# A change to a kernel

A Trainium2 kernel in Tile. Each change is traced through the code before it is run; then its result is given, and at the end why.

## The inputs

From the reference program:

~~~python
D_MODEL = 1024
BATCH = 1
SEQ = 1024
DEPTH = 1
GRID_W = 64
CTX_LEN = 256
D_SSD = D_MODEL
SSD_HEADDIM = 64
SSD_HEADS = D_SSD // SSD_HEADDIM
SSD_GROUPS = 4
SSD_HEADS_PER_GROUP = SSD_HEADS // SSD_GROUPS
SSD_STATE = 128
CONV_W = 5
CHUNK = 128
CONV_DIM = D_SSD + 2 * SSD_GROUPS * SSD_STATE
D_FOURIER = D_MODEL // 2
FOURIER_GROUPS = 4
FOURIER_CH = D_FOURIER // FOURIER_GROUPS
D_MIX = D_SSD + D_FOURIER
D_PROJ = D_SSD + CONV_DIM + 2 * SSD_HEADS + D_FOURIER
N_EXPERT_GROUPS = 4
EXPERTS_PER_GROUP = 8
N_EXPERTS = N_EXPERT_GROUPS * EXPERTS_PER_GROUP
TOP_K_INNER = 2
D_EXPERT = D_MODEL // 2
EXPERT_BLOCK = 128
EPS = 1e-6
kernel_name = 'hybrid_ssd_fourier_hmoe_dit_block'
_drawn_inputs = setup_inputs
def setup_inputs(seed: int = 0) -> dict:
    key = jax.random.key(seed)
    ks = jax.random.split(key, 26)
    f32 = jnp.float32
    def nrm(k, shape, scale):
        return jax.random.normal(k, shape, f32) * scale
    def gain(k, shape):
        return 1.0 + 0.05 * jax.random.normal(k, shape, f32)
    dt0 = jnp.exp(jax.random.uniform(ks[10], (DEPTH, 2, SSD_HEADS), f32,
                                     math.log(1e-3), math.log(1e-1)))
    dt_bias = dt0 + jnp.log(-jnp.expm1(-dt0))
    a_log = jnp.log(jax.random.uniform(ks[11], (DEPTH, 2, SSD_HEADS), f32, 1.0, 16.0))
    return {
        'x': nrm(ks[0], (BATCH, SEQ, D_MODEL), 1.0),
        'c': nrm(ks[1], (BATCH, D_MODEL), 1.0),
        'ctx': nrm(ks[2], (BATCH, CTX_LEN, D_MODEL), 1.0),
        'c_ctx': nrm(ks[3], (D_MODEL,), 1.0),
        'w_mod': nrm(ks[4], (DEPTH, D_MODEL, 6 * D_MODEL), D_MODEL ** -0.5),
        'b_mod': nrm(ks[5], (DEPTH, 6 * D_MODEL), 0.02),
        'norm1': gain(ks[6], (DEPTH, D_MODEL)),
        'w_in': nrm(ks[7], (DEPTH, D_MODEL, D_PROJ), D_MODEL ** -0.5),
        'conv_w': nrm(ks[8], (DEPTH, CONV_W, CONV_DIM), CONV_W ** -0.5),
        'conv_b': nrm(ks[9], (DEPTH, CONV_DIM), 0.02),
        'dt_bias': dt_bias,
        'a_log': a_log,
        'd_skip': gain(ks[12], (DEPTH, SSD_HEADS)),
        'ssd_norm': gain(ks[13], (DEPTH, D_SSD)),
        'w_four': nrm(ks[14], (DEPTH, FOURIER_GROUPS, FOURIER_CH, FOURIER_CH), FOURIER_CH ** -0.5),
        'w_out': nrm(ks[15], (DEPTH, D_MIX, D_MODEL), D_MIX ** -0.5),
        'norm2': gain(ks[16], (DEPTH, D_MODEL)),
        'w_rg': nrm(ks[17], (DEPTH, D_MODEL, N_EXPERT_GROUPS), D_MODEL ** -0.5),
        'b_rg': nrm(ks[18], (DEPTH, N_EXPERT_GROUPS), 0.01),
        'w_re': nrm(ks[19], (DEPTH, N_EXPERT_GROUPS, D_MODEL, EXPERTS_PER_GROUP), D_MODEL ** -0.5),
        'b_re': nrm(ks[20], (DEPTH, N_EXPERT_GROUPS, EXPERTS_PER_GROUP), 0.01),
        'w_eg': nrm(ks[21], (DEPTH, N_EXPERTS, D_MODEL, D_EXPERT), D_MODEL ** -0.5),
        'w_eu': nrm(ks[22], (DEPTH, N_EXPERTS, D_MODEL, D_EXPERT), D_MODEL ** -0.5),
        'w_ed': nrm(ks[23], (DEPTH, N_EXPERTS, D_EXPERT, D_MODEL), D_EXPERT ** -0.5),
        'final_norm': gain(ks[24], (D_MODEL,)),
    }
def setup_inputs(seed=0):
    import zlib
    import numpy as np
    out = dict(_drawn_inputs(seed))
    spreads = {}
    factors = {'d_skip': 5.047, 'b_rg': 3.161, 'b_re': 3.959}
    for name, (base, spread) in spreads.items():
        noise = np.random.default_rng([zlib.crc32(name.encode()), seed]).standard_normal(out[name].shape)
        drawn = base * np.exp(spread * noise) if base else spread * noise
        out[name] = jnp.asarray(drawn.astype(out[name].dtype))
    for name, factor in factors.items():
        out[name] = (out[name] * factor).astype(out[name].dtype)
    return out
~~~

## The kernel

This version passes the check below. Parts that the changes do not touch are left out, as marked.

~~~python
import itertools
from contextlib import ExitStack
import concourse.bass as bass
import concourse.tile as tile
from concourse import mybir
from concourse._compat import with_exitstack
F32 = mybir.dt.float32
F32R = mybir.dt.float32r
I32 = mybir.dt.int32
AF = mybir.ActivationFunctionType
ALU = mybir.AluOpType
AX = mybir.AxisListType
PSUM = bass.MemoryType.PSUM
DRAM = bass.MemoryType.DRAM
P = 128
D = 1024
KT = D // P
L = 1024
LC = 256
NQ = (L + LC) // P
NLAT = L // P
EPS = 1e-6
COL_XS, COL_B, COL_C, COL_DT, COL_F = 1024, 2048, 2560, 3072, 3104
# ... lines 24 to 31 stand in the diff
NRAW = 12
NPRE = (10, 12)
AHEAD = 2
NSPL = 4
# ... lines 36 to 38 left out
def block_kernel(ctx: ExitStack, tc: tile.TileContext, A):
    nc = tc.nc
    V, S, G, T = nc.vector, nc.scalar, nc.gpsimd, nc.tensor
    const = ctx.enter_context(tc.tile_pool(name="const", bufs=1))
    ps = ctx.enter_context(tc.tile_pool(name="ps", bufs=8, space=PSUM))
    dram = ctx.enter_context(tc.tile_pool(name="dram", bufs=1, space=DRAM))
# ... lines 45 to 47 left out
    def row_ap(ap, n, parts=P):
        return bass.AP(tensor=ap.tensor, offset=ap.offset, ap=[[0, parts], [1, n]])
    phase1 = ctx.enter_context(ExitStack())
    wctx = ctx.enter_context(ExitStack())
    stream = wctx.enter_context(tc.tile_pool(name="stream", bufs=2, side="right"))
    begin = ctx.enter_context(ExitStack())
    rows = begin.enter_context(tc.tile_pool(name="rows", bufs=1, side="right"))
    ident0 = rows.tile([P, P], F32, name="ident0")
    nc.scalar.dma_start(ident0, A["k_ident"])
# ... lines 57 to 61 left out
    rows_c = rows.tile([16, P], F32, name="rows_c")
    for i, nm in enumerate(("c", "c_ctx")):
        nc.scalar.dma_start(rows_c[8 * i:8 * i + 8, :],
                            bass.AP(tensor=A[nm].tensor, offset=A[nm].offset, ap=[[P, 8], [1, P]]))
    rows_a = rows.tile([P, P], F32, name="rows_a")
    r = 0
    for nm, n in (("norm1", 8), ("ssd_norm", 8), ("conv_b", 16), ("conv_w", 80), ("b_mod", 16)):
        src = A[nm]
# ... lines 70 to 72 left out
    cols = const.tile([P, 144], F32, name="cols")
# ... lines 74 to 92 left out
    neg_half = const.tile([P, 10], F32, name="neg_half")
    V.memset(neg_half, -0.5)
    ones = const.tile([P, P], F32, name="ones")
    V.memset(ones, 1.0)
    def rsqrt_mean(out, ssq, n, eps, pool):
        t = pool.tile([P, out.shape[1]], F32, name="rs_t", bufs=2)
        V.tensor_scalar(t, ssq, 1.0 / n, eps, op0=ALU.mult, op1=ALU.add)
        G.tensor_tensor(out, t, neg_half[:, : out.shape[1]], op=ALU.pow)
    nc.gpsimd.dma_start(sel4, A["k_sel4"])
    nc.gpsimd.dma_start(tri, A["k_tri"])
    dsk = const.tile([P, 8], F32, name="dsk")
    for j in range(2):
        nc.gpsimd.dma_start(dsk[64 * j:64 * j + 64, :],
                            bass.AP(tensor=A["d_skip"].tensor, offset=A["d_skip"].offset + j, ap=[[0, 64], [2, 8]]))
    x_in = A["x"][0]
    ctx_in = A["ctx"][0]
    w_mod = A["w_mod"][0]
    w_in = A["w_in"][0]
    main = phase1.enter_context(tc.tile_pool(name="main", bufs=1))
    amod = main.tile([P, 2, 8], F32, name="amod")
    bmod = main.tile([P, 2, 8], F32, name="bmod")
    h_hi = main.tile([P, KT, L], F32R, name="h_hi")
    h_lo = main.tile([P, KT, L], F32R, name="h_lo")
    four_d = dram.tile([4, P, L], F32, name="four_d")
    mod_d = dram.tile([4, D], F32, name="mod_d")
    H0_d = dram.tile([P, 4, 2, 256], F32, name="H0_d")
    order = [(c, P) for g in range(4) for c in (COL_XS + g * 256, COL_XS + g * 256 + P, COL_B + g * P)]
    order.append((COL_DT, 32))
# ... lines 121 to 123 left out
    for g in range(4):
        order += [(g * 256 + m * P, P) for m in range(2)]
        if g < 3:
            order += [(c, P) for c in group_cols(g + 1)]
# ... lines 128 to 138 stand in the diff
        lo = stream.tile([P, KT, P], F32R, name="w_lo")
        S.activation(hi[:, :, :n], raw[:, :, :n], AF.Copy)
        G.tensor_tensor(lo[:, :, :n], raw[:, :, :n], hi[:, :, :n].bitcast(F32), op=ALU.subtract)
        ready.append((col, hi, lo))
    def next_w(col):
        if not ready:
            load_w()
        c, hi, lo = ready.pop(0)
        assert c == col
# ... lines 148 to 159 left out
    def hb(ap):
        return ap[:, :, None].to_broadcast([P, ap.shape[1], 64])
# ... lines 162 to 188 left out
    MW = 256
    def mod_rows(wp, slices, bufs=2, lag=1):
        def finish(s, acc, bm, n2):
            r, cs = s * MW // D, s * MW % D
            pt = bank((1, MW))
            T.matmul(pt, ones[:, 0:1], acc, start=True, stop=True)
            mr = wp.tile([1, MW], F32, name="mr")
            V.tensor_add(mr, pt, bm)
            if r == 2:
                V.scalar_tensor_tensor(mr, mr, 1.0, n2, op0=ALU.add, op1=ALU.mult)
            stores.append((mod_d[r:r + 1, cs:cs + MW], mr))
        prev, stores = [], []
        for s in slices:
            r, cs = s * MW // D, s * MW % D
# ... lines 203 to 270 left out
        S.activation(dhi, pt, AF.Identity, bias=bmod[:, j, k:k + 1], scale=amod[:, j, k:k + 1])
# ... lines 272 to 279 left out
    def mod_cols(n):
# ... lines 281 to 289 left out
        for i in range(KT):
            c0 = 16 * n + 2 * i
# ... lines 292 to 339 left out
    def latent_h():
        for hf in range(2):
# ... lines 342 to 345 left out
            for k in range(KT):
                if hf == 0 and k == 4:
                    norm_in(6, NQ)
                ts = slice(hf * 512, (hf + 1) * 512)
# ... lines 350 to 378 left out
    def dt_path(dp):
# ... lines 380 to 390 left out
        W = NQ * 32
# ... lines 392 to 400 left out
        S.activation(ex, ex, AF.Exp, scale=-1.0)
# ... lines 402 to 414 left out
        V.scalar_tensor_tensor(acc, acc, 2.0, sr, op0=ALU.add, op1=ALU.mult)
# ... lines 416 to 421 left out
        cs, tot = bank((P, W)), bank((P, W))
# ... lines 423 to 453 left out
    def context_states(cw):
        prev = None
        def finish(g, pss):
            h0 = cw.tile([P, 2, 256], F32, name="h0c")
            for d in range(2):
                V.tensor_mul(hv(h0[:, d, :]), hv(pss[0][:, d * 256:(d + 1) * 256]),
                             hb(dec[:, d, 1 if d == 0 else 0, 4 * g:4 * g + 4]))
                V.tensor_add(h0[:, d, :], h0[:, d, :], pss[1][:, d * 256:(d + 1) * 256])
            nc.sync.dma_start(H0_d[:, g], h0)
# ... lines 463 to 479 left out
    def proj_group(g, st):
# ... lines 481 to 483 left out
        for col, key in zip(group_cols(g), ("x0", "x1", "B", "C")):
# ... lines 485 to 487 left out
            dst = st["xs"][int(key[1])] if key[0] == "x" else st[key]
# ... lines 489 to 587 left out
    def ssd_group(g, st):
# ... lines 589 to 592 left out
        tok = gb.tile([P, NLAT, 384], F32, name="tok")
# ... lines 594 to 665 left out
        def gate(j, m):
# ... lines 667 to 669 left out
            ts = slice(j * 512, (j + 1) * 512)
# ... lines 671 to 676 left out
        last = NLAT - 1
# ... lines 678 to 721 left out
    begin.close()
    cwx.close()
    ga_ctx = ctx.enter_context(ExitStack())
    ga = ga_ctx.enter_context(tc.tile_pool(name="ga", bufs=1, side="right"))
    dtc = ctx.enter_context(ExitStack())
    dp = dtc.enter_context(tc.tile_pool(name="dtp", bufs=1))
    sp = dtc.enter_context(tc.tile_pool(name="csp", bufs=2))
    mdq = dtc.enter_context(tc.tile_pool(name="mdq", bufs=1))
    weave((chain(dt_path(dp), context_rest(), context_states(sp)), 38.0), (proj_group(0, sts[0]), 4 * TILE_W),
          (mod_rows(mdq, range(4, 12), 6, 2), 18.0))
    dtc.close()
    cstage.close()
    gb = ssd_ctx.enter_context(tc.tile_pool(name="gb", bufs=1))
    wk = ssd_ctx.enter_context(tc.tile_pool(name="wk", bufs=2))
    for g in range(4):
        nxt, w = [proj_z(g, sts[g])], 2
        if g < 3:
            nxt.append(proj_group(g + 1, sts[g + 1]))
# ... lines 740 to 744 left out
    ssd_ctx.close()
    phase1.close()
    late = ctx.enter_context(tc.tile_pool(name="late", bufs=1))
    g2row = late.tile([P, D], F32, name="g2row")
    NTAB = NE + NFIX + NX
# ... lines 750 to 755 stand in the diff
    iot = late.tile([P, NE], F32, name="iot")
# ... lines 757 to 763 stand in the diff
    gates = late.tile([P, NLAT, 2], F32, name="gates")
    base = late.tile([P, NLAT + 1, NE], F32, name="base")
    moe_ctx = ctx.enter_context(ExitStack())
    raw_pool = moe_ctx.enter_context(tc.tile_pool(name="raw", bufs=1))
    places_free = list(range(NRAW))
    def new_raw(shape, dt=F32):
        n = places_free.pop(0)
        return n, raw_pool.tile(shape, dt, name="e_raw", tag=f"e_raw{n}")
    phase2 = ctx.enter_context(ExitStack())
# ... lines 773 to 780 stand in the diff
    def load_wo(j, pool, tag, bufs, eng):
        n, k2 = j // 6, j % 6 * 2
        wo_raw[j] = pool.tile([P, 2, 512], F32, name="wo_raw", tag=tag, bufs=bufs)
        eng.dma_start(wo_raw[j], A["w_out"][0, k2 * P:(k2 + 2) * P, n * 512:(n + 1) * 512]
                      .rearrange("(k p) n -> p k n", p=P))
    def split_wo(j):
        w, raw = wo[j], wo_raw[j]
        if j % 6 < 4:
            for i in range(2):
                sn = sn_cols[:, j % 6 * 2 + i:j % 6 * 2 + i + 1]
                S.activation(w[:, 0, i], raw[:, i], AF.Copy, scale=sn)
                V.scalar_tensor_tensor(w[:, 1, i], raw[:, i], sn, w[:, 0, i].bitcast(F32), op0=ALU.mult,
                                       op1=ALU.subtract)
        else:
            S.activation(w[:, 0], raw, AF.Copy)
            V.tensor_tensor(w[:, 1], raw, w[:, 0].bitcast(F32), op=ALU.subtract)
    def tokens(g):
        edge, pab = specs.pop(g)
        ft = fo.tile([P, L], F32, name="ft", bufs=2)
# ... lines 800 to 832 left out
        G.tensor_tensor(mlo, mx, mhi.bitcast(F32), op=ALU.subtract)
# ... lines 834 to 836 left out
    def prep_rs(c):
        pr = bank((P, 1))
        T.matmul(pr, reds.pop(c), ones[:, 0:1], start=True, stop=True)
        rss[c] = opl.tile([P, 1], F32, name="rs")
        rsqrt_mean(rss[c], pr, D, 4 * EPS, opl)
# ... lines 842 to 868 left out
                load_ga(3 + i)
            yield 0.1
    weave((four_back(), 24.0), (prep_first(), 1.3))
# ... lines 872 to 877 stand in the diff
    nc.sync.dma_start(wr[:, :, 0:4], A["w_rg"][0].rearrange("(k p) g -> p k g", p=P))
    for g in range(4):
        nc.sync.dma_start(wr[:, :, 4 + 8 * g:12 + 8 * g], A["w_re"][0, g].rearrange("(k p) e -> p k e", p=P))
    br = op.tile([P, 36], F32, name="br")
    nc.sync.dma_start(br[:, 0:4], row_ap(A["b_rg"], 4))
    nc.sync.dma_start(br[:, 4:36], row_ap(A["b_re"], 32))
    mrows = op.tile([16, P], F32, name="mrows")
    nc.sync.dma_start(mrows, mod_d[1:3, :].rearrange("r (k p) -> (r k) p", p=P))
    def prep_four(c):
        split_mix(four_d, c, 4, ow)
        x1s[c] = ow.tile([P, D], F32, name="x1", bufs=3)
        return nc.sync.dma_start(x1s[c], x_in[c * P:(c + 1) * P, :])
    last_load = prep_four(0)
    for i in range(3, 6):
        load_wo(WO_ORDER[6 + i], ow, ("x1T", "x1T", "x1")[i - 3], (2, 2, 3)[i - 3], nc.sync)
# ... lines 893 to 896 left out
    for j, nm in ((0, "g1row"), (2, "a2row"), (1, "s2row")):
        row[j] = op.tile([P, D], F32, name=nm)
        with tc.issue_after(last_load.ins):
            nc.sync.dma_start(row[j], mod_d[j:j + 1, :].to_broadcast([P, D]))
# ... lines 901 to 903 left out
    def router_weights():
# ... lines 905 to 907 left out
        V.tensor_tensor(wra, wr, mcol[:, 8:16, None].to_broadcast([P, KT, 36]), op=ALU.mult)
        pt = bank((P, 36))
        for k in range(KT):
            T.matmul(pt, mcol[:, k:k + 1].to_broadcast([P, P]), wr[:, k, :], start=(k == 0), stop=(k == KT - 1))
        V.tensor_add(br, br, pt)
# ... lines 913 to 922 stand in the diff
    MT = 0.65
    def product(units):
        for c, n, part in units:
            if (c, 8) in mh:
                parts[c] = mh.pop((c, 8)) + mh.pop((c, 4))
                sq2s[c] = ow.tile([P, 2], F32, name="sq2", bufs=3)
            ks = range(8, 12) if part else range(0, 8)
            pt = acc[n, part] = bank()
            if (c, n, part) == (NLAT - 1, 1, 1):
                t = ow.tile([P, 512], F32, name="mixt")
                V.tensor_scalar_mul(t, acc[n, 0], rss[c])
                mix_in(c, slice(n * 512, (n + 1) * 512), t)
# ... lines 935 to 940 left out
            if part:
                cs = slice(n * 512, (n + 1) * 512)
                t = ow.tile([P, 512], F32, name="mixt")
                if (c, n, part) == (NLAT - 1, 1, 1):
                    for i in range(2):
                        ci = slice(n * 512 + i * 256, n * 512 + (i + 1) * 256)
# ... lines 947 to 949 left out
                else:
                    S.activation(t, acc[n, 0], AF.Copy, scale=rss[c])
                    V.tensor_add(t, t, pt)
                    mix_in(c, cs, t)
                S.activation(t, x1s[c][:, cs], AF.Square, accum_out=sq2s[c][:, n:n + 1])
    def second_norm(c):
        ts = slice(c * P, (c + 1) * P)
        x1, sq2 = x1s[c], sq2s[c]
# ... lines 958 to 960 left out
    def second_mod(c):
        ts = slice(c * P, (c + 1) * P)
        x1, sq2 = x1s[c], sq2s[c]
# ... lines 964 to 970 left out
    def turn(c, halves=(0, 1)):
        if 0 in halves:
            x1Ts[c] = ow.tile([P, KT, P], F32, name="x1T")
# ... lines 974 to 980 left out
    def router(c, halves=(0, 1)):
# ... lines 982 to 989 left out
        if c % 2 == 0:
            lgs[c // 2] = ow.tile([P, 2, 36], F32, name="lg")
        lg = lgs[c // 2]
        V.scalar_tensor_tensor(lg[:, c % 2], pt, sq2s[c][:, 1:2], br, op0=ALU.mult, op1=ALU.add)
    def rt(n, name):
        return ow.tile([P, 2, n], F32, name=name, bufs=1)
    def bc(ap, n):
        return ap.to_broadcast([P, 2, n])
    def io(n):
        return iot[:, None, 0:n].to_broadcast([P, 2, n])
    def first_max(vals, n, name):
        m = rt(1, name + "_m")
        V.tensor_reduce(m, vals, axis=AX.X, op=ALU.max)
        t = rt(n, name + "_t")
        V.tensor_tensor(t, vals, bc(m, n), op=ALU.is_lt)
        V.scalar_tensor_tensor(t, t, 64.0, io(n), op0=ALU.mult, op1=ALU.add)
# ... lines 1006 to 1011 stand in the diff
        lgg = lg[:, :, 0:4]
        mg, ig = first_max(lgg, 4, "fg")
        eg = rt(4, "eg")
# ... lines 1015 to 1017 left out
        V.tensor_reduce(pg, eg, axis=AX.X, op=ALU.add)
        V.reciprocal(pg, pg)
        og = rt(4, "og")
        V.tensor_tensor(og, io(4), bc(ig, 4), op=ALU.is_equal)
        sl4 = ow.tile([P, 2, 4, 8], F32, name="sl4", bufs=1)
        V.tensor_tensor(sl4, lg[:, :, 4:36].rearrange("p c (g e) -> p c g e", g=4),
                        og[:, :, :, None].to_broadcast([P, 2, 4, 8]), op=ALU.mult)
        sl = rt(8, "sl")
        V.tensor_reduce(sl, sl4.rearrange("p c g e -> p c e g"), axis=AX.X, op=ALU.add)
# ... lines 1027 to 1030 left out
        V.tensor_tensor(o1, io(8), bc(i1, 8), op=ALU.is_equal)
# ... lines 1032 to 1036 left out
        V.tensor_tensor(o2, io(8), bc(i2, 8), op=ALU.is_equal)
        zs = rt(1, "zs")
        V.tensor_reduce(zs, es, axis=AX.X, op=ALU.add)
        V.reciprocal(zs, zs)
        V.tensor_tensor(es, es, bc(zs, 8), op=ALU.mult)
        pj = rt(2, "pj")
        st8 = rt(8, "st8")
        for j, o in enumerate((o1, o2)):
            V.tensor_tensor(st8, es, o, op=ALU.mult)
            V.tensor_reduce(pj[:, :, j:j + 1], st8, axis=AX.X, op=ALU.add)
        ps2 = rt(1, "ps2")
        V.tensor_reduce(ps2, pj, axis=AX.X, op=ALU.add)
        V.reciprocal(ps2, ps2)
        V.tensor_tensor(ps2, ps2, pg, op=ALU.mult)
        V.tensor_tensor(gates[:, c0:c0 + 2, :], pj, bc(ps2, 2), op=ALU.mult)
# ... lines 1052 to 1054 left out
        ohr = oh[:, c0:c0 + 2]
# ... lines 1056 to 1060 left out
    def places(r):
        c0 = 2 * r
        ohr = oh[:, c0:c0 + 2]
        bothf = boths.pop(r).rearrange("p c e -> p (c e)")
# ... lines 1065 to 1067 left out
        for i in range(2):
            V.tensor_add(base[:, c0 + i + 1, :], base[:, c0 + i, :], pp[:, (2 + i) * NE:(3 + i) * NE])
        pos = rt(NE, "pos")
        V.tensor_add(pos, base[:, c0:c0 + 2, :], pp[:, 0:2 * NE].rearrange("p (c e) -> p c e", e=NE))
        pm = ow.tile([P, 2, 2, NE], F32, name="pm", bufs=1)
# ... lines 1073 to 1079 stand in the diff
        ohs = ow.tile([P, 2, 2, P], F32, name="ohs", bufs=1)
        for i in range(2):
            for j in range(2):
                V.tensor_scalar(ohs[:, i, j], iotp, posj[:, c0 + i, j:j + 1], None, op0=ALU.is_equal)
        slotp[r] = ohs, rv
    def tables_of(r):
        ohs, rv = slotp.pop(r)
# ... lines 1087 to 1095 left out
    w_g, w_u, w_d = A["w_eg"][0], A["w_eu"][0], A["w_ed"][0]
    def load_part(e, i):
        w = (w_g, w_u, w_d)[i // 2]
        w = w[e] if isinstance(e, int) else w[bass.ds(e, 1)].rearrange("o k n -> (o k) n")
        place, raw = new_raw([P, 4, 512])
        if i < 4:
            load = nc.sync.dma_start(raw, w.rearrange("(p k) n -> p k n", p=P)[:, i % 2 * 4:i % 2 * 4 + 4, :])
        else:
            load = nc.sync.dma_start(raw.rearrange("p (k j) n -> p k (j n)", j=2),
                                     w[i % 2 * 2 * P:(i % 2 + 1) * 2 * P, :].rearrange("(k p) n -> p k n", p=P))
        loads.append(load.ins)
        if len(loads) > AHEAD:
            tc.add_manual_dep(load.ins, loads[-1 - AHEAD].name,
                              mybir.DependencyInfo(mybir.DependencyClass.Sync, mybir.DependencyReason.DATA),
# ... lines 1110 to 1121 stand in the diff
        b, f, f2 = group
        return [(b, 0), (f, 0), (f, 1), (b, 1), (f2, 0), (f2, 1), (b, 2), (f, 2), (f2, 2)]
    seq = [(st, 2 * u + i) for g in groups for st, u in units_of(g) for i in range(2)]
    weights, regs = {}, {}
    def load_ahead(upto=NE, n=None):
        for j in range(len(weights), n or len(seq)):
            st, i = seq[j]
            if st >= upto or not places_free:
                break
            if st >= K0 and st not in regs:
                col = steps[st][0]
                regs[st] = nc.values_load(perm[0:1, col:col + 1], engines=[mybir.EngineType.SP], min_val=0,
                                          max_val=NE - 1)
            weights[st, i] = load_part(regs.get(st, st), i)
# ... lines 1136 to 1141 stand in the diff
    mid_c = [[(c, n, part) for n in range(2) for part in range(2)] for c in range(1, N1)]
    last_c = [(c, n, part) for n in range(2) for c in (N1, N1 + 1) for part in range(2)]
    def end_tile(c):
        second_norm(c)
        if c < NLAT - 1:
            second_mod(c)
        if c + 2 < NLAT:
# ... lines 1149 to 1151 left out
    def at(t, f, *args):
        tasks.append((t, f, args))
# ... lines 1154 to 1176 left out
    for i, dt in enumerate(itertools.chain(*(product(u) for u in (first_c, *mid_c, last_c)))):
        now += dt
        if i % 4 == 3:
            next(g2gen, None)
        while tasks and tasks[0][0] <= now + 0.01:
            _, f, args = tasks.pop(0)
            f(*args)
    second_norm(NLAT - 1)
# ... lines 1185 to 1188 left out
    nc.sync.dma_start(g2row, mod_d[3:4, :].to_broadcast([P, D]))
    load_ahead(K0, NPRE[0])
    turn(NLAT - 1, [1])
    router(NLAT - 1, [1])
    route(3)
    second_mod(NLAT - 1)
    load_ahead(K0, NPRE[1])
# ... lines 1196 to 1201 stand in the diff
    def tmp(shape, name, dt=F32):
        return mp.tile(shape, dt, name=name, bufs=1)
    def sums(row, name):
        t = tmp([P, 2, NE], name)
        V.tensor_copy(t[:, 0], row)
        for i, d in enumerate((1, 2, 4, 8, 16)):
            a, b = t[:, i % 2], t[:, (i + 1) % 2]
            V.tensor_copy(b[:, 0:d], a[:, 0:d])
            V.tensor_add(b[:, d:], a[:, d:], a[:, 0:NE - d])
        return t[:, 1]
# ... lines 1212 to 1224 stand in the diff
        V.scalar_tensor_tensor(key, base[0:NE, NLAT, :], float(NE), iot[0:NE], op0=ALU.mult, op1=ALU.subtract)
        V.tensor_scalar(key[:, 0:K0], iot[0:NE, 0:K0], -1.0, -float(NE), op0=ALU.mult, op1=ALU.add)
        kc, rc = tmp([NE, 1], "rk_kc"), tmp([NE, 1], "rk_rc")
        V.tensor_mul(t, key, eye)
        V.tensor_reduce(kc, t, axis=AX.X, op=ALU.add)
        V.tensor_scalar(t, key, kc, None, op0=ALU.is_gt)
        V.tensor_reduce(rc, t, axis=AX.X, op=ALU.add)
# ... lines 1232 to 1238 stand in the diff
        tt = tmp([NE, 2 * P], "rk_tt")
        V.tensor_copy(tt, pt)
        pp = bank((P, 3 * NE))
        T.matmul(pp[0:1, 2 * NE:], pc, pm, start=True, stop=True)
        for i in range(2):
            T.matmul(pp[:, i * NE:(i + 1) * NE], tt[:, i * P:(i + 1) * P], pm, start=True, stop=True)
# ... lines 1245 to 1250 stand in the diff
        for v, g in itertools.groupby([2 * P] * NFIX + ROWS[NFIX:]):
            m = len(list(g))
            V.memset(cap[:, r:r + m], float(v))
# ... lines 1254 to 1256 left out
        V.tensor_reduce(cc, cap, axis=AX.X, op=ALU.add)
        return rc, cc
    def more_tables(rc, cc):
        t = tmp
        NO = NFIX + NX
        pr = bank((P, 2 * NE))
        for i, c in enumerate((rc, cc)):
            T.matmul(pr[:, i * NE:(i + 1) * NE], c.to_broadcast([NE, P]), ident[0:NE, 0:NE], start=True, stop=True)
# ... lines 1265 to 1267 left out
        ovi = t([P, NE], "ovi", I32)
        V.tensor_sub(ov, base[:, NLAT, :], rk[:, 1])
        V.tensor_scalar_add(ovi, ov, 127.0)
        V.tensor_scalar(ovi, ovi, 7, None, op0=ALU.arith_shift_right)
        V.tensor_copy(ov, ovi)
        V.tensor_scalar_max(ov, ov, 0.0)
        inc = sums(ov, "rk_c2")
# ... lines 1275 to 1281 stand in the diff
        V.tensor_reduce(oc, cmp, axis=AX.X, op=ALU.add)
        yield
        po = bank((1, NX))
        T.matmul(po, oc, ident[0:NX, 0:NX], start=True, stop=True)
        oef = t([1, NX + 1], "oef")
        V.tensor_copy(oef[:, 0:NX], po)
        V.tensor_copy(oef[:, NX:], inc[0:1, NE - 1:NE])
        V.tensor_copy(noe, oef)
        yield
        N2 = NLAT * 2
# ... lines 1292 to 1294 left out
        for i, row in enumerate((rk[:, 0], rk[:, 1], ob)):
            x = t([P, N2], f"ovx{i}")
            V.tensor_tensor(om, ohn, row[:, None, :].to_broadcast([P, N2, NE]), op=ALU.mult)
            V.tensor_reduce(x[:, :, None], om, axis=AX.X, op=ALU.add)
            xs3.append(x)
            yield
        xr, xc, xo = xs3
        V.tensor_sub(xc, posj.rearrange("p c j -> p (c j)"), xc)
        bi, bf = t([P, N2], "ovbi", I32), t([P, N2], "ovbf")
        V.tensor_copy(bi, xc)
        V.tensor_scalar(bi, bi, 7, None, op0=ALU.arith_shift_right)
        V.tensor_copy(bf, bi)
        slot = t([P, N2], "ovsl")
        V.scalar_tensor_tensor(slot, bf, -128.0, xc, op0=ALU.mult, op1=ALU.add)
        xq, g2 = t([P, N2], "ovxq"), t([P, N2], "ovg2")
        V.scalar_tensor_tensor(xq, xo, NFIX + 1.0, bf, op0=ALU.add, op1=ALU.add)
        V.scalar_tensor_tensor(xq, bf, 0.0, xq, op0=ALU.is_ge, op1=ALU.mult)
        V.tensor_scalar(g2, xr, float(NFIX), None, op0=ALU.is_lt)
        V.scalar_tensor_tensor(g2, bf, -1.0, g2, op0=ALU.is_equal, op1=ALU.mult)
# ... lines 1314 to 1321 stand in the diff
        for m in range(0, N2, 4):
            px = bank((P, 2 * NO))
            for n in range(m, m + 4):
                ohx = mp.tile([P, NO], F32, name="ohx")
                V.tensor_scalar(ohx, iot[:, 0:NO], xq[:, n:n + 1], None, op0=ALU.is_equal)
                ohs = mp.tile([P, P], F32, name="ohs")
                V.tensor_scalar(ohs, iotp, slot[:, n:n + 1], None, op0=ALU.is_equal)
                rv = mp.tile([P, 2, NO], F32, name="rv")
                V.tensor_scalar_mul(rv[:, 0], ohx, tv[:, n:n + 1])
                V.tensor_scalar_mul(rv[:, 1], ohx, gf[:, n:n + 1])
                T.matmul(px, ohs, rv.rearrange("p a b -> p (a b)"), start=(n == m), stop=(n == m + 3))
            if m:
                V.tensor_add(acc, acc, px)
            else:
# ... lines 1336 to 1341 stand in the diff
        lo = mp.tile([P, 2, 512], F32R, name="e_lo", bufs=NSPL)
        w = raw[:, k:k + 2, :]
        S.activation(hi, w, AF.Copy)
        V.tensor_tensor(lo, w, hi.bitcast(F32), op=ALU.subtract)
        return hi, lo
    def kind_of(cols):
        return "three" if len(cols) > 1 else "two" if rows_of(cols[0]) in TWO else "one"
    def turned(src, kind, name, kt):
        n = src.shape[0]
        def new(part, m, dt):
            t = mp.tile([P, kt, P], dt, name=name + part, tag=name, bufs=XBUFS[name])
            return t.rearrange("p k t -> p (k t)")[:, 0:kt * m].rearrange("p (k t) -> p k t", t=m)
        whole = None
        if kind == "one":
            whole = new("w", n, F32)
        elif kind == "two":
# ... lines 1358 to 1361 left out
        for j in range(0, kt, 4):
            pt = bank((P, 4 * n))
            for i in range(4):
                T.transpose(pt[:, i * n:(i + 1) * n], src[:, (j + i) * P:(j + i + 1) * P], ident[:n, :n])
            pt = pt.rearrange("p (k t) -> p k t", t=n)
            if kind == "one":
# ... lines 1368 to 1371 left out
        return (whole,) if kind == "one" else (hi, lo, whole)
    def mm(out, kind, x, k, w, i, first, last):
        if kind == "one":
# ... lines 1375 to 1377 left out
        if kind == "three":
            T.matmul(out, xh[:, k, :], w[0][:, i, :], start=first, stop=False)
            T.matmul(out, xh[:, k, :], w[1][:, i, :], start=False, stop=False)
            T.matmul(out, xl[:, k, :], w[0][:, i, :], start=False, stop=last)
            return
        low = lambda: T.matmul(out[0:xh.shape[2]], xh[:, k, :], w[1][:, i, :], start=False, stop=False)
        if last:
            low()
        T.matmul(out, both[:, k, :], w[0][:, i, :], start=first, stop=last)
        if not last:
            low()
    def rows_bank(kind, x):
        return bank(((x[2] if kind == "two" else x[0]).shape[2], 512))
# ... lines 1391 to 1397 left out
    def half_up(kind, xs, st, i0, mid):
        pts = [rows_bank(kind, x) for x in xs]
        for k2 in range(0, KT, 2):
            part = i0 + k2 // 4
            raw = weights[st, part][1]
            w = raw[:, k2 % 4:k2 % 4 + 2, :] if kind == "one" else split(raw, k2 % 4)
            for x, pt in zip(xs, pts):
                for i in range(2):
                    mm(pt, kind, x, k2 + i, w, i, k2 + i == 0, k2 + i == KT - 1)
            if k2 % 4:
                done(st, part)
            if k2 == 4:
# ... lines 1410 to 1416 stand in the diff
            w = raw[:, k % 2 * 2:k % 2 * 2 + 2, :] if kind == "one" else split(raw, k % 2 * 2)
            for n in range(2):
                for a, pt in zip(as_, pts[n]):
                    mm(pt, kind, a, k, w, n, k == 0, k == 3)
            if k % 2:
                done(st, 4 + k // 2)
            if k == 1:
                mid()
        for n in range(2):
            ns = slice(n * 512, (n + 1) * 512)
            for col, y, pt in zip(cols, ys, pts[n]):
                m = rows_of(col)
# ... lines 1429 to 1437 stand in the diff
        return t
    def up_prod(t, pu):
        n = t.shape[0]
        a = mp.tile([P, 512], F32, name="e_a", tag="e_t", bufs=5)[:n]
        V.tensor_mul(a, t, folded(pu, a))
        return a
    class Expert:
        def __init__(self, st, cols):
            self.st, self.cols, self.kind = st, cols, kind_of(cols)
        def fetch(self):
            self.rows = [gather(c) for c in self.cols]
        def turn_x(self):
            self.xs = [turned(x, self.kind, "xe", KT) for x in self.rows]
        def turn_a(self):
            self.ats = [turned(a, self.kind, "ae", 4) for a in self.as_]
        def unit(self, u, mid):
            if u == 0:
                pg = half_up(self.kind, self.xs, self.st, 0, mid)
                self.ts = [up_gate(p, rows_of(c)) for p, c in zip(pg, self.cols)]
            elif u == 1:
# ... lines 1458 to 1468 stand in the diff
        regs[e] = nc.values_load(first[:, e:e + 1], engines=[mybir.EngineType.SP], min_val=0, max_val=NE - 1)
    load_ahead(K0)
    tables = more_tables(*rank_experts())
# ... lines 1472 to 1477 stand in the diff
            for _ in tables:
                pass
        for st in then:
            experts[st].fetch()
        units = units_of(group)
# ... lines 1483 to 1501 stand in the diff
            more_expert = Expert(NE + j, [col])
            more_expert.fetch()
            more_expert.turn_x()
            for u in range(3):
# ... lines 1506 to 1528 stand in the diff
    t = {}
    t["k_ident"] = np.eye(P, dtype=np.float32)
    le = (i[:, None] <= i[None, :])
    t["k_tri"] = np.stack([le, le.T], 1).astype(np.float32)
    t["k_sel4"] = np.tile(np.eye(2, dtype=np.float32), (2, 1))
    t["k_mask"] = (np.stack([~le, ~le.T], 1) * np.float32(-1e30)).astype(np.float32)
    n = np.arange(P)
    ang = 2 * np.pi * (n[:, None] * n[None, :] % P) / P
    t["k_dft"] = (np.stack([np.cos(ang), np.sin(ang)], 1) / np.sqrt(L * P)).astype(np.float32)
    n = np.arange(256)
    tab = np.zeros((4, 2, P, 256))
    for q, (f, odd) in enumerate(((np.cos, 0), (np.cos, 1), (np.sin, 0), (np.sin, 1))):
        tab[q] = f((2 * np.pi / L) * (n[:, None] * (2 * n[None, :] + odd) % L)).reshape(2, P, 256)
    t["k_tab"] = np.ascontiguousarray(tab.transpose(2, 0, 1, 3)).astype(np.float32)
    t["k_alt"] = np.where(n % 2 == 0, 1.0, -1.0).astype(np.float32)[None]
# ... lines 1544 to 1553 stand in the diff
        "final_norm"]
def kernel(**inputs):
    import numpy as np
    import concourse.bacc as bacc
    from concourse.bass_utils import run_bass_kernel_spmd
    nc = bacc.Bacc("TRN2", target_bir_lowering=False, num_devices=1)
    arrays = {n: np.ascontiguousarray(inputs[n]) for n in _INS}
    arrays.update(_tables())
    A = {}
    feed = {}
    for n, a in arrays.items():
        feed[f"in_{n}"] = a
        A[n] = nc.dram_tensor(f"in_{n}", a.shape, mybir.dt.from_np(a.dtype), kind="ExternalInput").ap()
    A["out"] = nc.dram_tensor("out_0", (1, L, D), F32, kind="ExternalOutput").ap()
    with tile.TileContext(nc) as tc:
        block_kernel(tc, A)
    r = run_bass_kernel_spmd(nc, [feed], core_ids=[0])
    return r.results[0]["out_0"]
~~~

## The check

Each version is built for the chip and then run in the instruction-level simulator with its race detector on. The run must end, and the outputs must be finite and agree with the reference within bounds. A version can fail by a data race, a semaphore race, a deadlock, NaN or inf, wrong values, a read of memory that it has not written, or a refusal by the build. The simulator fills memory that was never written with NaN and refuses most reads of bytes that still belong to an earlier tile. Tile gives a tile its slot at its first write; tiles of one tag take their slots in the order in which the code first writes them, while other ready work may be reordered; a deadlock over slots is found when the kernel is built. The race detector takes semaphore waits and drains, with what follows from them, as order. Queue order serves between TensorE's matmuls and transposes, except in the row-tile case below; on another engine it does not order a compute instruction's write after an earlier compute instruction's read, whatever the distance. It also counts as data races, when nothing orders them, two engines on one PSUM bank and 32-partition quadrant, reads included; two matmuls from different row tiles of one tiling mode into one bank and quadrant; and two Pool instructions in which different Q7 cores both read or both write the same 16 partitions, the cores being counted from each operand's start partition. A wait on an engine's compute instruction covers its earlier compute instructions. Most reads of SBUF or PSUM bytes last written under another tensor's name are refused, padding included.

## Change 1, to the kernel above

~~~diff
--- before.py
+++ after.py
@@ -24,8 +24,9 @@
 NE = 32
 K0 = 2
 NFIX = 3
-BIG = (3, 4, 5, 0, 6, 7, 1, 8, 9, 2, 10, 11)
-FEW = (2, 1, 2, 1, 2, 1, 1, 2, 1, 1, 2, 2)
+BIG = (3, 4, 5, 0, 6, 7, 1, 8, 9, 2, 10)
+FEW = (2, 1, 2, 1, 2, 2, 1, 2, 1, 2, 2)
+LAST = 11
 ROWS = [128] * 8 + [96] * 4 + [64] * 12 + [32] * 6 + [128] * K0
 TWO = (64, 32)
 NX = 20
@@ -128,11 +129,15 @@
     order += [(COL_F + g * P, P) for g in range(4)]
     ready = []
     nload = [0]
+    yb = dram.tile([2 * L, D], F32, name="yb")
     def load_w():
         if nload[0] == len(order):
             return
         col, n = order[nload[0]]
         nload[0] += 1
+        i = nload[0] - 20
+        if 0 <= i < 2 * NLAT:
+            nc.sync.dma_start(yb[i * P:(i + 1) * P], A["k_zero"].to_broadcast([P, D]))
         raw = stream.tile([P, KT, P], F32, name="w_raw")
         nc.sync.dma_start(raw[:, :, :n], w_in[:, col:col + n].rearrange("(k p) n -> p k n", p=P))
         hi = stream.tile([P, KT, P], F32R, name="w_hi")
@@ -750,6 +755,7 @@
     gate_t = late.tile([P, NTAB], F32, name="gate_t")
     tabs = late.tile([P, 2 * NE], F32, name="tabs")
     idx_t = late.tile([P, NTAB], I32, name="idx_t")
+    idx_x = late.tile([P, NTAB], I32, name="idx_x")
     perm = late.tile([1, NE], I32, name="perm")
     first = late.tile([1, K0], I32, name="first")
     noe = late.tile([1, NX + 1], I32, name="noe")
@@ -757,7 +763,7 @@
     nc.scalar.dma_start(iot, A["k_iota"])
     iotp = late.tile([P, P], F32, name="iotp")
     nc.scalar.dma_start(iotp, A["k_iotp"])
-    sid = late.tile([P, 2, NLAT + 1], F32, name="sid")
+    sid = late.tile([P, 2, 2 * NLAT], F32, name="sid")
     nc.scalar.dma_start(sid, A["k_tok"])
     oh = late.tile([P, NLAT, 2, NE], F32, name="oh")
     posj = late.tile([P, NLAT, 2], F32, name="posj")
@@ -773,8 +779,8 @@
     opl = phase2.enter_context(tc.tile_pool(name="opl", bufs=2))
     fo_ctx = ctx.enter_context(ExitStack())
     fo = fo_ctx.enter_context(tc.tile_pool(name="fo", bufs=1, side="right"))
-    xb = dram.tile([L + P, D], F32, name="xb")
-    hb2 = dram.tile([L + P, D], F32, name="hb2")
+    xb = dram.tile([L, D], F32, name="xb")
+    hb2 = dram.tile([L, D], F32, name="hb2")
     wo = [new_raw([P, 2, 2, 512], F32R)[1] for _ in range(NRAW)]
     places_free.extend(range(NRAW))
     wo_raw = {}
@@ -872,6 +878,8 @@
     fo_ctx.close()
     ga_ctx.close()
     wctx.close()
+    xgp = moe_ctx.enter_context(tc.tile_pool(name="xgp", bufs=1, side="right"))
+    xgs = [xgp.tile([P, D], F32, name=f"xg{i}") for i in range(2)]
     op = phase2.enter_context(tc.tile_pool(name="op", bufs=1, side="right"))
     ow = phase2.enter_context(tc.tile_pool(name="ow", bufs=2, side="right"))
     wr = op.tile([P, KT, 36], F32, name="wr")
@@ -913,10 +921,8 @@
     strict = op.tile([P, P], F32, name="strict")
     V.tensor_sub(strict, tri[:, 0, :], ident)
     V.memset(base[:, 0, :], 0.0)
-    zero = ow.tile([P, D], F32, name="zero", tag="x1T")
-    G.memset(zero, 0.0)
-    nc.scalar.dma_start(xb[L:L + P, :], zero)
-    nc.scalar.dma_start(hb2[L:L + P, :], zero)
+    for t in xgs:
+        G.memset(t, 0.0)
     def mix_in(c, cs, t):
         V.tensor_mul(t, t, g1row[:, cs])
         V.tensor_add(x1s[c][:, cs], x1s[c][:, cs], t)
@@ -1006,6 +1012,8 @@
         ix = rt(1, name + "_i")
         V.tensor_reduce(ix, t, axis=AX.X, op=ALU.min)
         return m, ix
+    def token_rows(cs):
+        V.tensor_scalar(idx_x[:, cs], idx_t[:, cs], 4 * L - 1 - L, None, op0=ALU.bitwise_and)
     def route(r):
         c0 = 2 * r
         lg = lgs.pop(r)
@@ -1073,7 +1081,7 @@
         V.tensor_tensor(pm, ohr, pos[:, :, None, :].to_broadcast([P, 2, 2, NE]), op=ALU.mult)
         V.tensor_reduce(posj[:, c0:c0 + 2, :], pm, axis=AX.X, op=ALU.add)
         tv = rt(2, "tv")
-        V.tensor_tensor(tv, sid[:, 0, c0:c0 + 2, None].to_broadcast([P, 2, 2]), posj[:, c0:c0 + 2, :], op=ALU.subtract)
+        V.tensor_tensor(tv, sid[:, 0, 2 * c0:2 * c0 + 4].rearrange("p (c j) -> p c j", j=2), posj[:, c0:c0 + 2, :], op=ALU.subtract)
         rv = ow.tile([P, 2, 2, 2, NE], F32, name="rv", bufs=1)
         V.tensor_tensor(rv[:, :, :, 1], ohr, gates[:, c0:c0 + 2, :, None].to_broadcast([P, 2, 2, NE]), op=ALU.mult)
         V.tensor_tensor(rv[:, :, :, 0], ohr, tv[:, :, :, None].to_broadcast([P, 2, 2, NE]), op=ALU.mult)
@@ -1110,12 +1118,18 @@
                               reason="loads in flight")
         return place, raw
     steps = [[NE - K0 + e] for e in range(K0)]
+    steps_last = NE - 1
     groups = [list(range(K0))]
-    few = iter(range(len(BIG), NE - K0))
+    few = iter(range(LAST + 1, NE - K0))
     for r, m in zip(BIG, FEW):
         groups.append(list(range(len(steps), len(steps) + 1 + m)))
         steps += [[r, NE + r] if r < NFIX else [r]] + [[next(few)] for _ in range(m)]
+    groups.append([len(steps)])
+    steps.append([LAST])
+    assert len(steps) == NE
     def units_of(group):
+        if len(group) == 1:
+            return [(group[0], u) for u in range(3)]
         if len(group) == 2:
             b, f = group
             return [(b, 0), (f, 0), (b, 1), (f, 1), (b, 2), (f, 2)]
@@ -1136,6 +1150,8 @@
     def done(st, i):
         places_free.append(weights[st, i][0])
         load_ahead()
+        if len(weights) == len(seq):
+            load_fins()
     CW = 24 * MT
     N1 = NLAT - 2
     first_c = [(0, n, part) for part in range(2) for n in range(2)]
@@ -1196,6 +1212,7 @@
     places(3)
     tables_of(3)
     V.tensor_scalar(idx_t[:, NE - K0:NE], tabs[:, 0:K0], sid[:, 1, 0:1], None, op0=ALU.add)
+    token_rows(slice(NE - K0, NE))
     V.tensor_copy(gate_t[:, NE - K0:NE], tabs[:, NE:NE + K0])
     phase2.close()
     mp = moe_ctx.enter_context(tc.tile_pool(name="moe", bufs=2))
@@ -1212,13 +1229,15 @@
     def rows_of(col):
         return ROWS[col] if col < NE else P
     last_gather = [None]
-    def gather(col):
-        n = rows_of(col)
-        xg = mp.tile([P, D], F32, name="xg", bufs=3)
-        i = G.indirect_dma_start(out=xg[:n], out_offset=None, in_=hb2,
-                                 in_offset=bass.IndirectOffsetOnAxis(ap=idx_t[:n, col:col + 1], axis=0))
+    taken = itertools.count()
+    def rows_at(src, idx, n, last=L - 1):
+        xg = xgs[next(taken) % len(xgs)]
+        i = G.indirect_dma_start(out=xg[:n], out_offset=None, in_=src, bounds_check=last, oob_is_err=False,
+                                 in_offset=bass.IndirectOffsetOnAxis(ap=idx[:n], axis=0))
         last_gather[0] = i.ins
         return xg[:n]
+    def gather(col):
+        return rows_at(hb2, idx_x[:, col:col + 1], rows_of(col))
     def rank_experts():
         eye = ident[0:NE, 0:NE]
         key, t = tmp([NE, NE], "rk_k"), tmp([NE, NE], "rk_t")
@@ -1232,7 +1251,7 @@
         pm = tmp([NE, NE], "rk_p")
         V.tensor_scalar(pm, iot[0:NE], rc, None, op0=ALU.is_equal)
         pc = tmp([NE, 1], "rk_pc")
-        V.tensor_scalar_add(pc, sid[0:NE, 1, 0:1], -float(L))
+        V.tensor_scalar_add(pc, sid[0:NE, 1, 0:1], -2.0 * L)
         pt = bank((NE, 2 * P))
         for i in range(2):
             T.transpose(pt[:, i * P:(i + 1) * P], tabs[:, i * NE:(i + 1) * NE], ident)
@@ -1245,6 +1264,7 @@
         n = NE - K0
         V.tensor_copy(perm, pp[0:1, 2 * NE:])
         V.tensor_scalar(idx_t[:, 0:n], pp[:, 0:n], sid[:, 1, 0:1], None, op0=ALU.add)
+        token_rows(slice(0, n))
         V.tensor_copy(gate_t[:, 0:n], pp[:, NE:NE + n])
         cap = tmp([NE, NE], "rk_cap")
         r = 0
@@ -1275,7 +1295,7 @@
         ob = t([P, NE], "ob")
         V.tensor_sub(ob, inc, ov)
         cmp, oc, pj = t([NX, NE], "cmp"), t([NX, 1], "oc"), t([NX, 1], "opj")
-        V.tensor_scalar_add(pj, sid[0:NX, 1, 0:1], -float(L))
+        V.tensor_scalar_add(pj, sid[0:NX, 1, 0:1], -2.0 * L)
         V.tensor_scalar(cmp, ob[0:NX], pj, None, op0=ALU.is_le)
         V.scalar_tensor_tensor(cmp, inc[0:NX], pj, cmp, op0=ALU.is_gt, op1=ALU.mult)
         V.tensor_mul(cmp, cmp, iot[0:NX])
@@ -1314,8 +1334,7 @@
         V.scalar_tensor_tensor(g2, xr, 1.0, g2, op0=ALU.add, op1=ALU.mult)
         V.scalar_tensor_tensor(xq, xq, -1.0, g2, op0=ALU.add, op1=ALU.add)
         tv = t([P, N2], "ovtv")
-        V.tensor_tensor(tv.rearrange("p (c j) -> p c j", j=2), sid[:, 0, 0:NLAT, None].to_broadcast([P, NLAT, 2]),
-                        slot.rearrange("p (c j) -> p c j", j=2), op=ALU.subtract)
+        V.tensor_sub(tv, sid[:, 0], slot)
         yield
         gf = gates.rearrange("p c j -> p (c j)")
         acc = t([P, 2 * NO], "ovacc")
@@ -1336,6 +1355,7 @@
                 V.tensor_copy(acc, px)
             yield
         V.tensor_scalar(idx_t[:, NE:], acc[:, 0:NO], sid[:, 1, 0:1], None, op0=ALU.add)
+        token_rows(slice(NE, NTAB))
         V.tensor_copy(gate_t[:, NE:], acc[:, NO:])
     def split(raw, k):
         hi = mp.tile([P, 2, 512], F32R, name="e_hi", bufs=NSPL)
@@ -1410,7 +1430,10 @@
                 mid()
         return pts
     def down(kind, cols, as_, st, mid):
-        ys = [mp.tile([P, D], F32, name="e_y", bufs=2)[:rows_of(col)] for col in cols]
+        if st == steps_last:
+            ys = [mp.tile([P, D], F32, name="e_yl", tag="e_lo", bufs=NSPL)[:rows_of(col)] for col in cols]
+        else:
+            ys = [mp.tile([P, D], F32, name="e_y", bufs=2)[:rows_of(col)] for col in cols]
         pts = [[rows_bank(kind, a) for a in as_] for _ in range(2)]
         for k in range(4):
             raw = weights[st, 4 + k // 2][1]
@@ -1429,9 +1452,12 @@
                 V.scalar_tensor_tensor(y[:, ns], folded(pt, y[:, ns]), gate_t[:m, col:col + 1], g2row[:m, ns],
                                        op0=ALU.mult, op1=ALU.mult)
         return list(zip(cols, ys))
-    def add_rows(col, y):
-        G.indirect_dma_start(out=xb, out_offset=bass.IndirectOffsetOnAxis(ap=idx_t[:rows_of(col), col:col + 1], axis=0),
-                             in_=y, in_offset=None, compute_op=ALU.add)
+    def put_rows(dst, idx, col, y, last):
+        return G.indirect_dma_start(
+            out=dst, out_offset=bass.IndirectOffsetOnAxis(ap=idx[:rows_of(col), col:col + 1], axis=0), in_=y,
+            in_offset=None, bounds_check=last, oob_is_err=False)
+    def keep_rows(col, y):
+        put_rows(yb, idx_t, col, y, 2 * L - 1)
     def up_gate(pg, n):
         t = mp.tile([P, 512], F32, name="e_t", bufs=5)[:n]
         S.activation(t, folded(pg, t), AF.Silu)
@@ -1458,11 +1484,15 @@
                 pu = half_up(self.kind, self.xs, self.st, 2, mid)
                 self.as_ = [up_prod(t, p) for t, p in zip(self.ts, pu)]
             else:
-                for col, y in down(self.kind, self.cols, self.ats, self.st, mid):
-                    add_rows(col, y)
+                self.ys = down(self.kind, self.cols, self.ats, self.st, mid)
+                if self.st != steps_last:
+                    for col, y in self.ys:
+                        keep_rows(col, y)
     experts = [Expert(st, cols) for st, cols in enumerate(steps)]
     for st in groups[0]:
         experts[st].fetch()
+    xgs.append(mp.tile([P, D], F32, name="xg", bufs=1))
+    V.memset(xgs[-1], 0.0)
     for e in range(K0):
         with tc.issue_after(last_gather[0]):
             G.memset(first[:, e:e + 1], e)
@@ -1472,6 +1502,57 @@
     load_ahead()
     for st in groups[0]:
         experts[st].turn_x()
+    out = A["out"][0]
+    fin_x, fin_y, stores = {}, {}, []
+    fn = []
+    def norm_rows(src, n):
+        o = mp.tile([P, D], F32, name="fin_o", tag="e_hi", bufs=NSPL)[:n]
+        sq2 = mp.tile([P, 2], F32, name="fsq")
+        S.activation(o, src, AF.Square, accum_out=sq2[:n, 0:1])
+        t = mp.tile([P, 1], F32, name="fin_t")[:n]
+        V.tensor_scalar(t, sq2[:n, 0:1], 1.0 / D, EPS, op0=ALU.mult, op1=ALU.add)
+        G.tensor_tensor(sq2[:n, 1:2], t, neg_half[:n, 0:1], op=ALU.pow)
+        V.scalar_tensor_tensor(o, src, sq2[:n, 1:2], fn[0][:n], op0=ALU.mult, op1=ALU.mult)
+        return o
+    def load_fin(c):
+        place, raw = new_raw([P, 2, D])
+        if c < NLAT:
+            nc.sync.dma_start(raw, xb[c * P:(c + 2) * P].rearrange("(c p) n -> p c n", p=P))
+            fin_x[c], fin_x[c + 1] = raw[:, 0], raw[:, 1]
+        else:
+            nc.sync.dma_start(raw, yb.rearrange("(j t) n -> t j n", j=2)[(c - NLAT) * P:(c - NLAT + 1) * P])
+            fin_y[c - NLAT] = raw, place
+    def load_fins():
+        if not fn and not todo_first:
+            fn.append(mp.tile([P, D], F32, name="fn", tag="e_lo", bufs=NSPL))
+            nc.sync.dma_start(fn[0], row_ap(A["final_norm"], D))
+        while places_free and fin_todo and (fin_todo[0] < NLAT or not todo_first):
+            load_fin(fin_todo.pop(0))
+    todo_first = [True]
+    fin_todo = [*range(0, NLAT, 2), *range(NLAT, 2 * NLAT)]
+    def fin(c):
+        y, place = fin_y.pop(c)
+        x = fin_x.pop(c)
+        V.tensor_add(x, x, y[:, 0])
+        V.tensor_add(x, x, y[:, 1])
+        places_free.append(place)
+        load_fins()
+        stores.append(nc.scalar.dma_start(out[c * P:(c + 1) * P, :], norm_rows(x, P)))
+    def other_rows(col):
+        n = rows_of(col)
+        V.tensor_scalar(idx_o, idx_t[:, col:col + 1], L, None, op0=ALU.bitwise_xor)
+        x = rows_at(xb, idx_x[:, col:col + 1], n)
+        V.tensor_add(x, x, rows_at(yb, idx_o, n, 2 * L - 1))
+        return x
+    def finish(col, y, s):
+        V.tensor_add(s, s, y)
+        put = put_rows(out, idx_x, col, norm_rows(s, rows_of(col)), L - 1)
+        for st in stores:
+            tc.add_manual_dep(put.ins, st.ins.name,
+                              mybir.DependencyInfo(mybir.DependencyClass.Sync, mybir.DependencyReason.DATA),
+                              reason="rows written before")
+        stores[:] = [put]
+    idx_o = late.tile([P, 1], I32, name="idx_o")
     for n, group in enumerate(groups):
         then = groups[n + 1] if n + 1 < len(groups) else []
         if any(len(steps[st]) > 1 for st in then):
@@ -1483,19 +1564,35 @@
         at_mid = {}
         for st in group:
             u = units.index((st, 1)) + 1
-            at_mid.setdefault(u, []).append(experts[st].turn_a)
+            if then:
+                at_mid.setdefault(u, []).append(experts[st].turn_a)
         for i, st in enumerate(then):
             at_mid.setdefault(max(len(units) - len(group) + i - 1, 0), []).append(experts[st].turn_x)
         for i, (st, u) in enumerate(units):
             def mid():
                 for f in at_mid.get(i, []):
                     f()
+                if not then:
+                    for c in ((0,), (3, 4), (5, 6))[u]:
+                        fin(c)
+            if not then and u == 2:
+                experts[st].turn_a()
             experts[st].unit(u, mid)
             if n or i > 2:
                 next(tables, None)
-    n_more = nc.values_load(noe[0:1, NX:NX + 1], min_val=0, max_val=NX)
+            if not then and u == 0:
+                fin(1)
+                fin(2)
+                s = other_rows(LAST)
+        if len(then) == 1:
+            todo_first.clear()
+            load_fins()
+            n_more = nc.values_load(noe[0:1, NX:NX + 1], min_val=0, max_val=NX)
+    fin(7)
     def more(j):
         with tc.If(n_more > j):
+            if j == 0:
+                keep_rows(*experts[-1].ys[0])
             e = nc.values_load(noe[0:1, j:j + 1], min_val=0, max_val=NE - 1)
             col = NE + NFIX + j
             weights.update({(NE + j, i): load_part(e, i) for i in range(6)})
@@ -1506,23 +1603,11 @@
                 if u == 2:
                     more_expert.turn_a()
                 more_expert.unit(u, lambda: None)
+            finish(*more_expert.ys[0], other_rows(col))
             if j + 1 < NX:
                 more(j + 1)
+    finish(*experts[-1].ys[0], s)
     more(0)
-    moe_ctx.close()
-    fp = ctx.enter_context(tc.tile_pool(name="fin", bufs=NLAT))
-    fn = fp.tile([P, D], F32, name="fn", bufs=1)
-    nc.scalar.dma_start(fn, row_ap(A["final_norm"], D))
-    for c in range(NLAT):
-        ts = slice(c * P, (c + 1) * P)
-        xo = fp.tile([P, D], F32, name="xo")
-        nc.sync.dma_start(xo, xb[ts, :])
-        o = fp.tile([P, D], F32, name="o")
-        sq2 = fp.tile([P, 2], F32, name="fsq")
-        S.activation(o, xo, AF.Square, accum_out=sq2[:, 0:1])
-        rsqrt_mean(sq2[:, 1:2], sq2[:, 0:1], D, EPS, fp)
-        V.scalar_tensor_tensor(o, xo, sq2[:, 1:2], fn, op0=ALU.mult, op1=ALU.mult)
-        nc.scalar.dma_start(A["out"][0, ts, :], o)
 def _tables():
     import numpy as np
     i = np.arange(P)
@@ -1544,10 +1629,11 @@
     t["k_iota"] = np.tile(np.arange(NE, dtype=np.float32), (P, 1))
     t["k_iotp"] = np.tile(np.arange(P, dtype=np.float32), (P, 1))
     p = np.arange(P, dtype=np.float32)[:, None]
-    tok = np.zeros((P, 2, NLAT + 1), np.float32)
-    tok[:, 0, :NLAT] = np.arange(NLAT) * P + p - L
-    tok[:, 1] = L + p
+    tok = np.zeros((P, 2, 2 * NLAT), np.float32)
+    tok[:, 0] = np.arange(2 * NLAT) // 2 * P + p + np.arange(2 * NLAT) % 2 * L - 2 * L
+    tok[:, 1] = 2 * L + p
     t["k_tok"] = tok
+    t["k_zero"] = np.zeros((1, D), np.float32)
     return t
 _INS = ["x", "c", "ctx", "c_ctx", "w_mod", "b_mod", "norm1", "w_in", "conv_w", "conv_b", "dt_bias", "a_log",
         "d_skip", "ssd_norm", "w_four", "w_out", "norm2", "w_rg", "b_rg", "w_re", "b_re", "w_eg", "w_eu", "w_ed",
~~~

### Trace

1. The hunks in diff order.
 - `BIG`/`FEW` lose rank 11, which becomes `LAST`; two `FEW` entries change.
 - `yb` in DRAM, [2048, 1024], is zeroed by 16 DMAs from `load_w`.
 - `idx_x` is new; `sid` grows from 9 to 16 columns; `xb` and `hb2` lose their padding rows.
 - `xgs`: two fixed [128, 1024] tiles in `xgp`, zeroed on Pool; a third is appended later from `mp`.
 - `token_rows`, the `tv` formulas, the `-2L` offsets and `k_tok` change the row encoding.
 - `groups` gains a last group of one; `done` calls `load_fins`.
 - `gather` now takes rotating fixed tiles through `rows_at`, with a bounds check.
 - `down` puts the last y in tag `e_lo`; `keep_rows` writes `yb` instead of accumulating in `xb`.
 - The final norm moves into the last group (`fin`, `finish`, `other_rows`), using tags `e_raw*`, `e_hi`, `e_lo`.
 - The old tail is removed; `k_zero` is added.

2. Row encoding. Is a filled row decoded properly? `tok[:, 0]` at index 2c+j is 128c + p + 1024j - 2048. The slot is subtracted, then `sid[:, 1]` adds 2048 + slot: token + 1024j, within 0..2047. `token_rows` masks with 4*1024-1-1024 = 3071, which clears bit 10 only, giving the token. An empty row is 2048+p, stays 2048+p under the mask, and exceeds both 1023 and 2047, so gathers and scatters skip it. XOR 1024 swaps j and sends empty rows to 3072+p. `pc` and `pj` subtract 2048 and give p again. In `more_tables`, `sid[:, 0]` is [128,16] against `slot` [128,16]. The encoding closes.

3. Zeroing of `yb`. `nload` 20 to 35 gives i = 0..15, all 2048 rows. The printed order entries alone number 13 + 8 + 12 + 4 = 37, at least 35, so all 16 are issued if the loads are all consumed. Every row is defined before scatters and reads; `yb` is a Tile tile, so its writes and reads are tracked.

4. Step counts. `FEW` sums to 2+1+2+1+2+2+1+2+1+2+2 = 18 and `range(12, 30)` has 18. Steps: 2 + 11 + 18 + 1 = 32, so the assert holds.

5. Places at the end. With the last expert holding 6 of 12 places, four xb loads and two yb loads fit. In unit 0 the first `done` loads yb 2; `fin(0)` frees one for yb 3; the second `done` gives yb 4; `fin(1)` and `fin(2)` give 5 and 6; unit 1 gives 7. Each `fin_y.pop(c)` finds its entry. Each load waits only on earlier work, so no cycle is seen. Afterwards 8 places are free and an overflow expert needs 6.

6. Tag sharing. `fn` and `e_yl` are 4096 bytes each, like `e_lo`. Rank 11 has 96 rows, kind "one", so it takes no splits; two long-lived tiles in four slots hold up nothing.

7. Ordering of `out`. `finish` adds Sync edges from its put to all eight stores, then to the previous put. Does a token with two overflow assignments come out right? Each overflow expert's `unit` keeps its y in `yb` too, and the last expert's y is kept when j is 0, before this. Closed.

8. The gather buffers. Before, `xg = mp.tile([P, D], F32, name="xg", bufs=3)` created a new tile per call, so a fourth live gather would wait for a slot. Now `xg = xgs[next(taken) % len(xgs)]` returns the same tile again, and the dependency tracker only preserves program order on it. Question: are more than three gathers issued before their readers?
 Readers are `turn_x`, placed in `at_mid` of the current group, whereas `for st in then: experts[st].fetch()` issues every gather of the next group first.
 First trip: group 0 fetches steps 0 and 1 into tiles 0 and 1; the count is then 2 and the third tile exists.
 Next, rank 3 with two few: 3 gathers, tiles 2, 0, 1. The tracker makes the writes to 0 and 1 wait for earlier reads, group 0's `turn_x` having come before the loop. Fine.
 Rank 0: `[0, NE]` is 2 gathers, `FEW[3]` = 1: 3 in all. Rank 1: `FEW[6]` = 1: 3. Rank 2 is `BIG[9]`, and `FEW[9]` is now 2 where it was 1: 2 + 2 = 4 gathers.

9. Following rank 2 by hand. Gathers before it: 2, then 3, 2, 3, 3, 3, 3, 3, 3, 2 = 27. Numbers 27, 28, 29, 30 map to tiles 0, 1, 2, 0. Gather 27 is column 2 (128 rows); 28 is column 34; 29 and 30 are the two few. Few already consumed: 2+1+2+1+2+2+1+2+1 = 14, so these are ranks 26 and 27, both in the 32-row range of `ROWS`.
 Gather 30 thus writes rank 27's tokens into `xgs[0][:32]`, after gather 27 in program order and before any `turn_x`. The expert's `self.rows[0]` is still `xgs[0][:128]`; its `turned` reads come later and see rank 27's rows in the first slots.

10. Can the overwrite be harmless? Only if rank 27 has no tokens, as empty rows are skipped. There are 2048 assignments over 32 experts, mean 64; the router biases are about 0.03 to 0.04 against logits from near-unit inputs, so the third smallest of thirty still holds some tokens, perhaps a few tens. As many of rank 2's first slots then get another token's activations, multiplied by their own gates and written to `yb` under their own token. Is it a race instead? Both gathers write the same tile, so Tile orders gather 30 after gather 27, and the reads after both: ordered, finite, merely wrong. No NaN, since every row was set to zero or gathered.

11. Space. `xgp` adds 8 KiB per partition on the right during the mixing phase; the total cannot be formed from the printed lines. In the expert phase it replaces two of the old three `xg` slots.

12. Weighing. Indexing, places, tags and output order hold. The certain fault is the fourth gather of rank 2's group into a three-tile ring with readers later in program order. It should yield finite outputs with a few tens of token rows carrying a wrong expert contribution. A build refusal for space is the lesser alternative.

Verdict before the run: it gives wrong values (chance of passing: 8 in 100).

### Result

The version passed the check.

## Why change 1 passed

A near version deadlocked:

~~~text
DeadlockException: Deadlock detected!
Tile e_y_12829 (needed by I-12757, BassTileConditionalBlock from kernel.py::1587) is waiting for a slot of tag 'e_y' (without tag= or offset=, a tile's tag is its name) of pool 'moe' (bufs=2); only 1 of that tag's slots is held (by e_y_12593), but this control-flow block can't start until as many are free as its body uses.
If the tiles on a line above must be live at the same time, raise bufs= for their tag or give some of them another tag.
  line 1647, in kernel: with tile.TileContext(nc) as tc:
~~~

From that version to this one:

~~~diff
--- before.py
+++ after.py
@@ -130,4 +130,5 @@
     ready = []
     nload = [0]
+    yb = dram.tile([2 * L, D], F32, name="yb")
     def load_w():
         if nload[0] == len(order):
@@ -135,4 +136,7 @@
         col, n = order[nload[0]]
         nload[0] += 1
+        i = nload[0] - 20
+        if 0 <= i < 2 * NLAT:
+            nc.sync.dma_start(yb[i * P:(i + 1) * P], A["k_zero"].to_broadcast([P, D]))
         raw = stream.tile([P, KT, P], F32, name="w_raw")
         nc.sync.dma_start(raw[:, :, :n], w_in[:, col:col + n].rearrange("(k p) n -> p k n", p=P))
@@ -778,5 +782,4 @@
     xb = dram.tile([L, D], F32, name="xb")
     hb2 = dram.tile([L, D], F32, name="hb2")
-    yb = dram.tile([2 * L, D], F32, name="yb")
     wo = [new_raw([P, 2, 2, 512], F32R)[1] for _ in range(NRAW)]
     places_free.extend(range(NRAW))
@@ -1428,5 +1431,8 @@
         return pts
     def down(kind, cols, as_, st, mid):
-        ys = [mp.tile([P, D], F32, name="e_y", bufs=2)[:rows_of(col)] for col in cols]
+        if st == steps_last:
+            ys = [mp.tile([P, D], F32, name="e_yl", tag="e_lo", bufs=NSPL)[:rows_of(col)] for col in cols]
+        else:
+            ys = [mp.tile([P, D], F32, name="e_y", bufs=2)[:rows_of(col)] for col in cols]
         pts = [[rows_bank(kind, a) for a in as_] for _ in range(2)]
         for k in range(4):
@@ -1518,5 +1524,5 @@
             fin_y[c - NLAT] = raw, place
     def load_fins():
-        if not fn:
+        if not fn and not todo_first:
             fn.append(mp.tile([P, D], F32, name="fn", tag="e_lo", bufs=NSPL))
             nc.sync.dma_start(fn[0], row_ap(A["final_norm"], D))
@@ -1628,4 +1634,5 @@
     tok[:, 1] = 2 * L + p
     t["k_tok"] = tok
+    t["k_zero"] = np.zeros((1, D), np.float32)
     return t
 _INS = ["x", "c", "ctx", "c_ctx", "w_mod", "b_mod", "norm1", "w_in", "conv_w", "conv_b", "dt_bias", "a_log",
~~~

The place that decided the near version is the last expert's output, which stays live past its own group. `finish(*experts[-1].ys[0], s)` reads it, and `keep_rows(*experts[-1].ys[0])` reads it again inside `with tc.If(n_more > j)`. That body also runs an expert, whose `down` takes an `e_y` tile.

The message states what held this block up: it could not start until as many `e_y` slots were free as its body uses. In the near version `e_y_12593` held one of the two `e_y` slots; it must be the last expert's output, the only `e_y` tile made before the outermost `tc.If` and read inside it. The block could not start while that slot was held.

Here `if st == steps_last:` gives that output `name="e_yl", tag="e_lo", bufs=NSPL`, so it holds no `e_y` slot. It and `fn` hold two of the four `e_lo` slots. The overflow bodies need none: `rows_of` gives P for their single column, so the kind is "one" and `split` is not called. `if not fn and not todo_first` also delays `fn` until every group before the last has made its splits.

The four-gather reuse of `xgs[0]` remains in the passing code. Why it does no visible harm is not shown. Either rank 27 holds no tokens in the tested draw, so that its skipped rows overwrite nothing, or it holds so few that the check's bounds admit the wrong rows; neither is measured here.

On a chip. No chip run of this version is shown, and a pass in the simulator leaves that open.

The trace in hindsight. The verdict of step 12 was false, and the estimate of step 10 under it was never computed. The recount of step 9 stands: 27 earlier gathers, then numbers 27 to 30, with 30 writing `xgs[0][:32]` before the reader of 27. But "still holds some tokens, perhaps a few tens" was taken from a mean of 64 and small biases. The logits also carry a shift common to all tokens, `V.tensor_add(br, br, pt)`, and rank 27 is near the bottom of a sort by count. With `oob_is_err=False` an empty expert writes no rows. The count had to be computed from the inputs; step 12 called the fault certain without it. It also did not weigh a few wrong rows against the check's bounds. A fault on other inputs is not ruled out.

Step 6 saw `e_yl` and `fn` but asked only whether `split` would starve. Apart from the raw places that step 5 counted, no step asked which slots stay held when `tc.If` is entered, though `keep_rows(*experts[-1].ys[0])` inside it shows a tile living across the block's start, and the body's `down` shows the tag needed.

To carry over. When a tile is kept live into a conditional block, count that tag's free slots at the block's start against the further tiles of that tag that its body takes. When a bounds-checked gather reuses a tile too early, find how many rows it actually writes before calling the damage certain.
